# A change to a kernel

A Trainium2 kernel in raw Bass. Each change is traced through the code before it is run; then its result is given, and at the end why.

## The inputs

From the reference program:

~~~python
D_MODEL = 2048
BATCH = 1
SEQ = 256
DEPTH = 1
N_META = 16
EPS = 1e-6
HG_HEADS = 8
HG_KDIM = 128
HG_VDIM = 128
HG_WIDTH_K = HG_HEADS * HG_KDIM
HG_WIDTH_V = HG_HEADS * HG_VDIM
HG_CHUNK = 64
AT_HEADS = 8
AT_HDIM = 128
AT_WIDTH = AT_HEADS * AT_HDIM
IDX_HEADS = 16
IDX_HDIM = 64
IDX_TOPK_MAX = 256
Q_BLOCK = 128
D_FF = 5632
CONV_W = 3
IN_SIZES = (HG_WIDTH_K, HG_WIDTH_K, HG_WIDTH_V, HG_WIDTH_V,
            AT_WIDTH, AT_WIDTH, AT_WIDTH,
            IDX_HEADS * IDX_HDIM, IDX_HDIM, IDX_HEADS,
            D_MODEL, D_MODEL)
D_IN = sum(IN_SIZES)
kernel_name = "hgrn2_dsa_gated_hybrid_block"
_drawn_inputs = setup_inputs
def setup_inputs(seed: int = 0) -> dict:
    key = jax.random.key(seed)
    ks = jax.random.split(key, 20)
    nrm = jax.random.normal
    f32 = jnp.float32
    def gain(k, shape):
        return 1.0 + 0.02 * nrm(k, shape, f32)
    return {
        "x": nrm(ks[0], (BATCH, SEQ, D_MODEL), f32),
        "meta_tokens": nrm(ks[1], (N_META, D_MODEL), f32),
        "attn_norm_w": gain(ks[2], (DEPTH, D_MODEL)),
        "w_in": nrm(ks[3], (DEPTH, D_MODEL, D_IN), f32) * D_MODEL ** -0.5,
        "hgrn_lb_logits": 0.5 * nrm(ks[4], (DEPTH + 1, HG_WIDTH_K), f32),
        "hgrn_norm_w": gain(ks[5], (DEPTH, HG_VDIM)),
        "idx_k_norm_w": gain(ks[6], (DEPTH, IDX_HDIM)),
        "w_branch_hgrn": nrm(ks[7], (DEPTH, HG_WIDTH_V, D_MODEL), f32) * HG_WIDTH_V ** -0.5,
        "w_branch_dsa": nrm(ks[8], (DEPTH, AT_WIDTH, D_MODEL), f32) * AT_WIDTH ** -0.5,
        "w_out": nrm(ks[9], (DEPTH, D_MODEL, D_MODEL), f32) * D_MODEL ** -0.5,
        "ffn_norm_w": gain(ks[10], (DEPTH, D_MODEL)),
        "w_ffn_gate": nrm(ks[11], (DEPTH, D_MODEL, D_FF), f32) * D_MODEL ** -0.5,
        "w_ffn_up": nrm(ks[12], (DEPTH, D_MODEL, D_FF), f32) * D_MODEL ** -0.5,
        "ffn_conv_w": nrm(ks[13], (DEPTH, CONV_W, D_FF), f32) * CONV_W ** -0.5,
        "ffn_conv_b": 0.01 * nrm(ks[14], (DEPTH, D_FF), f32),
        "w_ffn_down": nrm(ks[15], (DEPTH, D_FF, D_MODEL), f32) * D_FF ** -0.5,
        "final_norm_w": gain(ks[16], (D_MODEL,)),
    }
def setup_inputs(seed=0):
    import zlib
    import numpy as np
    out = dict(_drawn_inputs(seed))
    spreads = {}
    factors = {'attn_norm_w': 2.87,
     'hgrn_lb_logits': 2.773,
     'hgrn_norm_w': 6.902,
     'idx_k_norm_w': 3.861,
     'ffn_norm_w': 3.937,
     'ffn_conv_b': 28.5,
     'final_norm_w': 8.42}
    for name, (base, spread) in spreads.items():
        noise = np.random.default_rng([zlib.crc32(name.encode()), seed]).standard_normal(out[name].shape)
        drawn = base * np.exp(spread * noise) if base else spread * noise
        out[name] = __import__('jax').numpy.asarray(drawn.astype(out[name].dtype))
    for name, factor in factors.items():
        out[name] = (out[name] * factor).astype(out[name].dtype)
    return out
~~~

## The kernel

This version passes the check below. Parts that the changes do not touch are left out, as marked.

~~~python
from contextlib import ExitStack
import concourse.bass as bass
from concourse import mybir
F32 = mybir.dt.float32
F32R = mybir.dt.float32r
ACT = mybir.ActivationFunctionType
ALU = mybir.AluOpType
AX = mybir.AxisListType
ds = bass.ds
P = 128
D = 2048
KT = D // P
META, SEQ = 16, 256
T = META + SEQ
T0 = META - 2
TQ = T - T0
# ... lines 17 to 19 left out
FH = FT // 2
CH = 16
# ... lines 22 to 35 left out
U_G = U_ATT + 24
U_MERGE = U_G + 8
U_OUT = U_MERGE + 16
# ... lines 39 to 44 left out
V_ATTN, V_FFN, V_LB0, V_LB1, V_HGN, V_IDXK, V_CB = 0, 16, 32, 40, 48, 49, 50
V_A = 94
# ... lines 47 to 53 left out
class Steps:
    def __init__(self, sem):
        self.sem, self.base, self.per, self.i, self.j = sem, 0, 0, None, 0
    def enter(self, i, per):
        self.base, self.i, self.per, self.j = self.base + self.j, i, per, 0
    def leave(self, times):
        assert self.j == self.per, (self.j, self.per)
        self.base, self.i, self.j = self.base + self.per * times, None, 0
    def value(self):
        return self.base + self.j if self.i is None else self.i * self.per + (self.base + self.j)
    def link(self, eng, ins):
        ins.then_inc(self.sem, 1)
        self.j += 1
        eng.wait_ge(self.sem, self.value())
def hybrid_block(nc, x, meta_tokens, attn_norm_w, w_in, hgrn_lb_logits, hgrn_norm_w, idx_k_norm_w,
# ... lines 69 to 71 left out
    with ctx:
# ... lines 73 to 75 left out
        def at(name, offset, shape, dt=F32):
            size = 4
            for n in shape[1:]:
                size *= n
            assert offset + size <= SLAB, (name, offset + size)
            return nc.alloc_sbuf_tensor_at(name, shape, dt, offset=ORIGIN + offset, align_bytes=8)
# ... lines 82 to 84 left out
        w_hi = [at(f"w_hi{i}", 32768 + 8192 * i, [P, KT, P], F32R) for i in range(4)]
        w_lo = [at(f"w_lo{i}", 65536 + 8192 * i, [P, KT, P], F32R) for i in range(4)]
        down_hi, down_lo = ([t[:].rearrange("p (a g) c -> p a (g c)", a=4) for t in w] for w in (w_hi, w_lo))
        UA = 98304
        u_hi = at("u_hi", UA, [P, KT, T], F32R)
        u_lo = at("u_lo", UA + 17408, [P, KT, T], F32R)
        u2_hi = at("u2_hi", UA, [P, KT, TQ], F32R)
        u2_lo = at("u2_lo", UA + 17408, [P, KT, TQ], F32R)
        R = [133120 + ZB * j for j in range(9)]
        m_hi = at("m_hi", R[0], [P, KT, TQ], F32R)
        m_lo = at("m_lo", R[0] + 16512, [P, KT, TQ], F32R)
        BIAS = R[8]
        STG = BIAS + 2304
        CON = STG + 4112
# ... lines 99 to 139 left out
        z_g = at("z_g", R[3], [P, HEADS, TQ])
        o_sq = at("o_sq", R[0], [P, HEADS, TQ])
        o_rs = at("o_rs", R[1], [P, HEADS, TQ])
        yh_hi = at("yh_hi", UA, [P, HEADS, TQ], F32R)
        yh_lo = at("yh_lo", UA + 8704, [P, HEADS, TQ], F32R)
# ... lines 145 to 151 stand in the diff
        g_raw = [at(f"g_raw{a}", BIAS + 1032 * a, [P, TQ]) for a in range(2)]
        hid_hi = at("hid_hi", R[0], [P, FH, SEQ], F32R)
        hid_lo = at("hid_lo", R[0] + FH * SEQ * 4, [P, FH, SEQ], F32R)
        conv = [at(f"conv{a}", R[7] + 5184 + 1024 * a, [P, SEQ]) for a in range(2)]
        h_tok = [at(f"h_tok{c}", HRES + 8256 * c, [P, 2, D // 2]) for c in range(2)]
        fin_row = at("fin_row", UA, [P, D])
# ... lines 158 to 161 left out
        bias = at("bias", BIAS, [P, 2, T])
        bias2 = at("bias2", BIAS + 2176, [2, CH])
        ident = at("ident", CON, [P, P])
        ones = at("ones", CON + 512, [P, P])
        vec_a = at("vec_a", CON + 1152, [P, V_A])
        vec_b = at("vec_b", CON + 1536, [P, V_B])
        vec_c = at("vec_c", CON + 1888, [P, V_C])
        eps = at("eps", CON + 2144, [P, 1])
        spare = at("spare", CON + 2152, [P, 6])
        lb = at("lb", CON + 2176, [P, 4, HEADS])
        rstat = at("rstat", CON + 2304, [P, 8])
        iw_tok = at("iw_tok", CON + 2336, [P, 2, IDXH])
# ... lines 174 to 179 stand in the diff
        hi_half = sem("hi_half")
        lo_half = sem("lo_half")
        hi_ready = sem("hi_ready")
        lo_ready = sem("lo_ready")
        projected = sem("projected")
# ... lines 185 to 187 left out
        out_free = sem("out_free")
        ff_taken = sem("ff_taken")
        down_added = sem("down_added")
# ... lines 191 to 261 left out
        ya_ready = sem("ya_ready")
# ... lines 263 to 268 left out
        yh_hi_ready = sem("yh_hi_ready")
        yh_ready = sem("yh_ready")
        gate_in = [sem(f"gate_in{a}") for a in range(4)]
        gate_sig = sem("gate_sig")
# ... lines 273 to 280 stand in the diff
        u2h_ready = sem("u2h_ready")
        u2l_ready = sem("u2l_ready")
        conv_ready = sem("conv_ready")
        silu_ready = sem("silu_ready")
        hid_ready = sem("hid_ready")
        hidh_ready = sem("hidh_ready")
        hidl_ready = sem("hidl_ready")
# ... lines 288 to 301 left out
        wo_cols = w_out[0].rearrange("(k p) n -> p k n", p=P)
        wg_cols = w_ffn_gate[0].rearrange("(k p) n -> p k n", p=P)
        wu_cols = w_ffn_up[0].rearrange("(k p) n -> p k n", p=P)
        bh_cols = w_branch_hgrn[0].rearrange("(k p) n -> p k n", p=P)
# ... lines 306 to 311 stand in the diff
        landed_by = [16 * sum(loads[p % 2:p + 1:2]) for p in range(N_PANELS)]
        def down_at(j, i):
            q = 4 * (j // 2) + i
            return q // FH, q % FH
        def down_bank(half, chunk, u, t):
            return 4 * ((chunk + half + 1) % 2) + 2 * t + u
        def chunk_cols(c, t, u):
            return h_tok[c][:, t, :].rearrange("p (g u c) -> p u g c", u=2, c=P)[:, u, :, :]
        @block.sync
        def _(sp):
# ... lines 322 to 324 left out
            sp.dma_start(x_tok[0][P - META:P, :], meta_tokens).then_inc(x_in[0], 16)
            for t in range(2):
                sp.dma_start(x_tok[1 + t][:], x_rows[:, t, :]).then_inc(x_in[1 + t], 16)
            sp.dma_start(raw[0][:, :, 0:KEYS], w_cols[:, :, C_IK:C_IK + KEYS]).then_inc(landed[0], 16)
            def load(p, slot, source, guarded=True):
                if guarded:
                    sp.wait_ge(lo_ready, 2 * p - 2)
                sp.dma_start(raw[slot][:], source).then_inc(landed[slot], 16)
# ... lines 333 to 364 left out
            for half, (u_ff, u_down) in enumerate(((U_FF, U_DOWN), (U_FF2, U_DOWN2))):
# ... lines 366 to 369 left out
                for j in range(0, FH, 2):
                    p = (u_down + j) // 2
                    sp.wait_ge(lo_ready, 2 * p - 2)
                    for a, b in ((0, 2), (2, 4)) if p in split else ((0, 4),):
                        c, f = down_at(j, a)
                        rows = slice(half * FH + f, half * FH + f + b - a)
                        sp.dma_start(raw_d[p % 2][:, a:b, :], wd_rows[:, rows, 1024 * c:1024 * c + 1024])\
                          .then_inc(landed[p % 2], 16)
                    if half == 1 and j == 4:
                        sp.wait_ge(projected, u_down)
# ... lines 380 to 388 left out
        def _(pool):
            steps = Steps(pool_step)
# ... lines 391 to 459 left out
            with pool.Fori(1, 8) as h:
                pool.wait_ge(logits, h)
                stage_head(h)
            def gate_pair(n, slot):
                pool.dma_start(gates[slot][:], gate_spill[:, :, :].rearrange("p (g k) t -> p g k t", g=2)
                               [:, :, n, :]).then_inc(gate_in[slot], 16)
            pool.wait_ge(qkv_staged, 3 * HEADS)
            for n in range(4):
                gate_pair(n, n)
            with pool.Fori(1, 4) as i:
                for a in range(4):
                    pool.wait_ge(m_ready, 4 * i + (a - 3))
# ... lines 472 to 480 stand in the diff
                ins = pool.tensor_tensor(h_sq[:], src, src, ALU.mult)
                if last:
                    ins.then_inc(ssq_ready, 1)
                else:
                    steps.link(pool, ins)
# ... lines 486 to 506 stand in the diff
            def products(acc, s, ks, mov_hi, mov_lo, wk=None, first=0, last=KT - 1):
                for k in ks:
                    mm(acc, w_hi[s][:, k, :], mov_hi(k), start=(k == first), stop=False)
                    mm(acc, w_hi[s][:, k, :], mov_lo(k), start=False, stop=False)
                    ins = mm(acc, w_lo[s][:, k, :], mov_hi(k), start=False, stop=(k == last))
                return ins
            def tokens(t0, hi=u_hi, lo=u_lo, end=T):
                return lambda k: hi[:, k, t0:end], lambda k: lo[:, k, t0:end]
            def project(n, s, bank, t0, parts=((0, KT),), between=()):
                pe.wait_ge(lo_ready, n + 1)
                for q, (a, b) in enumerate(parts):
                    ins = products(ps[bank][:, 0:T - t0], s, range(a, b), *tokens(t0))
                    if q == len(parts) - 1:
                        ins.then_inc(projected, 1)
# ... lines 521 to 528 left out
            nc.tensor.transpose(ps[5][:, 0:KT], vec_rows[0:KT, 0, :], ident[0:KT, 0:KT]).then_inc(norm_turned, 1)
            warm_up(18)
            def keys(ks):
                for k in ks:
# ... lines 533 to 537 left out
                    if k == KT - 1:
                        ins.then_inc(projected, 2)
            beside = {7: (0, 2), 8: (2, 3), 9: (3, 4), 10: (4, 5), 11: (5, 6), 12: (6, 7), 13: (7, 8), 14: (8, 9),
                      15: (9, 10)}
            for k in range(KT):
# ... lines 543 to 552 left out
                bank, cols = ps[2 + k % 6], slice(P * k, P * k + P)
# ... lines 554 to 575 left out
            products(ps[0][:, 0:TQ], 2, range(8, KT), *tokens(T0)).then_inc(projected, 1)
# ... lines 577 to 615 left out
            def diagonal(g):
                pe.wait_ge(diag_taken, 2 * g)
                for a in range(2):
                    for j in range(4):
                        cols = slice(META + P * a, META + P * a + P)
# ... lines 621 to 645 left out
            def turn_v(h):
                pe.wait_ge(*((hv_copied, h - 1) if h >= 2 else (meta_taken, 4)))
                bank = ps[6 + h % 2]
# ... lines 649 to 651 left out
            def meta_outputs(g):
# ... lines 653 to 655 left out
                for j in range(4):
                    rows = slice(32 * j, 32 * j + CH)
                    mm(ps[2 + j][:, 0:TQ], v_meta[rows, g, :], intra_meta[rows, g, :], start=True, stop=False,
                       skip_group_check=True)
            def outputs(h):
                pe.wait_ge(hv_copied, h + 1)
                o, part = ps[2 + h % 4], intra[h // 4]
                mm(o[:, 2:TQ], v_tok[h % 2][:, 0, :], part[:, h % 4, 0::2, :], start=False, stop=False,
                   skip_group_check=True)
                mm(o[:, 2 + P:TQ], v_tok[h % 2][:, 1, :], part[:, h % 4, 1, :], start=False, stop=True,
                   skip_group_check=True).then_inc(o_made, 1)
# ... lines 667 to 694 left out
            def o_squares(h):
# ... lines 696 to 698 left out
                mm(ps[2 + h % 2][:, 0:TQ], ones[:], o_sq[:, h, :], start=True, stop=True).then_inc(o_sum, 1)
# ... lines 700 to 719 left out
            for i in range(2):
                for u in range(4):
                    def turn_p(i=i, u=u):
# ... lines 723 to 729 left out
                        nc.tensor.transpose(ps[7][0:CH, P:P + 2], probs2[:], ident[0:2, 0:2]).then_inc(p_turned, 1)
                    def values(i=i, u=u):
                        pe.wait_ge(o_std, HEADS)
                        pe.wait_ge(p_copied, 8 * i + 2 * (u + 1))
                        pe.wait_ge(ya_ready, 4 * i + (u + 1))
                        mm(ps[2][:, 0:TQ], v_keys[:, 0, :], p_first, start=True, stop=False, skip_group_check=True)
                        mm(ps[2][:, TQ - END:TQ], v_keys[:, 1, :], p_next, start=False, stop=False,
                           skip_group_check=True)
                        mm(ps[2][:, TQ - CH:TQ], v_keys[:, 2, :], p_last, start=False, stop=True,
                           skip_group_check=True).then_inc(pv_done, 1)
# ... lines 740 to 744 left out
            def attention_part(n, u):
                products(ps[2 * (u % 2)][:, 0:TQ], n % 4, range(8, 15), lambda k: ya_hi[:, k - 8, :],
                         lambda k: ya_lo[:, k - 8, :], first=8)
                if n == U_MERGE:
                    pe.wait_ge(ya_ready, 9)
                products(ps[2 * (u % 2)][:, 0:TQ], n % 4, (15,), lambda k: ya_hi[:, k - 8, :],
                         lambda k: ya_lo[:, k - 8, :], first=8)
            def hgrn_part(n, u):
# ... lines 753 to 757 left out
                ins.then_inc(projected, 1)
            pe.wait_ge(z_free, U_MERGE - 32 + 1)
            pe.wait_ge(ya_ready, 8)
            pe.wait_ge(lo_ready, U_MERGE + 1)
            attention_part(U_MERGE, 0)
            pe.wait_ge(lo_ready, U_MERGE + 2)
            attention_part(U_MERGE + 1, 1)
            pe.wait_ge(z_free, U_MERGE - 32 + 2)
            hgrn_part(U_MERGE, 0)
            hgrn_part(U_MERGE + 1, 1)
            for n in (U_MERGE + 2, U_MERGE + 3):
                pe.wait_ge(lo_ready, n + 1)
                pe.wait_ge(merge_free, n - U_MERGE + 1)
                attention_part(n, n - U_MERGE)
                hgrn_part(n, n - U_MERGE)
            with pe.Fori(0, 3) as i:
                for u in range(4):
                    n = U_MERGE + 4 + u
                    pe.wait_ge(lo_ready, 4 * i + (n + 1))
                    pe.wait_ge(merge_free, 4 * i + (u + 5))
                    attention_part(n, u)
                    hgrn_part(n, u)
            pe.wait_ge(m_ready, 14)
# ... lines 781 to 803 stand in the diff
                    t0, cols = (0, TQ) if u < 2 else (2, SEQ)
                    ins = products(ps[4 * half + u][:, 0:cols], (u_ff + u) % 4, ks, *tokens(t0, u2_hi, u2_lo, TQ))
                    if ks[-1] == KT - 1:
                        ins.then_inc(projected, 1)
                if half == 0:
                    pe.wait_ge(lo_ready, u_ff + 1)
                    pe.wait_ge(u2l_ready, 15)
                    gate_up(0, range(8))
                    pe.wait_ge(ssq_ready, 1)
                    mm(ps[4][:, 0:TQ], ones[:], ssq[:], start=True, stop=False)
                    pe.wait_ge(ssq_ready, 2)
                    mm(ps[4][:, 0:TQ], ones[:], h_sq[:], start=False, stop=True).then_inc(ssq_sum, 1)
                    gate_up(0, range(8, 15))
                    pe.wait_ge(u2l_ready, 16)
                    gate_up(0, (15,))
                    for u in range(1, 4):
                        pe.wait_ge(lo_ready, u_ff + u + 1)
                        gate_up(u, range(KT))
                else:
                    pe.wait_ge(down_added, 4)
                with pe.Fori(1 - half, FH // 2) as i:
                    for u in range(4):
# ... lines 826 to 845 stand in the diff
                                 skip_group_check=True)
                    return ins
                if half == 1:
                    pe.wait_ge(down_added, 8)
                tail = FH - 4 if half == 1 else FH
                for j in range(tail):
# ... lines 852 to 858 left out
                    down(j, 1).then_inc(projected, 1)
# ... lines 860 to 867 left out
        def _(act):
# ... lines 869 to 871 left out
            def round_unit(n, m, landed_at):
                if m > 3:
                    act.wait_ge(projected, n - 3)
# ... lines 875 to 878 left out
            def ahead(n):
                if n + 3 < U_END:
                    round_unit(n + 3, n + 3, landed_by[(n + 3) // 2])
# ... lines 882 to 893 left out
            def loop(n0, per, times, body, early=0):
                full = times
                while full > 1 and pace(n0 + early, per, full) is None:
                    full -= 1
                if full > 1:
                    grows = pace(n0 + early, per, full)
                    with act.Fori(0, full) as i:
                        for u in range(per):
                            m = n0 + early + u + 3
                            body(i, u, lambda m=m, g=grows[u]: round_unit(per * i + m, m, g * i + landed_by[m // 2]))
                for i in range(full if full > 1 else 0, times):
                    for u in range(per):
                        body(i, u, lambda n=n0 + early + per * i + u: ahead(n))
            act.wait_ge(consts, 4)
            activation(spare[:, 0:1], eps[:], ACT.Sqrt).then_inc(gates_free, 2)
            activation(spare[:, 1:2], eps[:], ACT.Copy).then_inc(relu_done, 4)
# ... lines 910 to 921 left out
            activation(rstat[:, 5:6], rstat[:, 2:3], ACT.Sqrt, bias=rstat[:, 7:8], scale=1.0 / D).then_inc(x_std, 1)
            def round_keys():
                act.wait_ge(landed[0], landed_by[0])
                activation(w_hi[0][:, :, 0:KEYS], raw[0][:, :, 0:KEYS], ACT.Copy).then_inc(hi_ready, 2)
            round_keys()
            act.wait_ge(norm_ready, 1)
            for k in range(KT):
                if k in (11, 13):
                    half, done = ((slice(0, 8), hi_half), (slice(8, KT), hi_ready))[k // 13]
                    act.wait_ge(landed[1], landed_by[1])
                    activation(w_hi[2][:, half, :], raw[1][:, half, 0:P], ACT.Copy).then_inc(done, 1)
# ... lines 933 to 980 left out
            def copy_v(h):
# ... lines 982 to 984 left out
                activation(v_tok[h % 2][:], ps[6 + h % 2][:, 0:2 * P].rearrange("p (a b) -> p a b", a=2),
                           ACT.Copy).then_inc(hv_copied, 1)
            def take_o(h):
                act.wait_ge(o_made, h + 1)
                activation(z_v[:, h, T0:T], ps[2 + h % 4][:, 0:TQ], ACT.Copy).then_inc(o_out, 1)
            for u in range(32):
# ... lines 991 to 1000 left out
                if u == 16:
# ... lines 1002 to 1006 left out
                    activation(xq_all[:], logs[:, :, META:T], ACT.Exp).then_inc(all_decay, 1)
                if u == 19:
                    act.wait_ge(meta_done, 1)
                    for g in range(2):
                        activation(intra_meta[:, g, 2:TQ], ps[2 + g][:, 0:SEQ], ACT.Copy).then_inc(meta_taken, 1)
# ... lines 1012 to 1024 left out
                act.wait_ge(projected, n + 1)
                activation(gate_st[b][:], ps[n % 2][:, 0:TQ], ACT.Copy).then_inc(gates_free, 1)
                act.wait_ge(gates_free, u + 3)
                act.dma_start(gate_spill[:, u, :], gate_st[b][:]).then_inc(spilled[b], 16)
            for u in range(24):
                h = u // 3
                ahead(U_ATT + u)
                if u % 3 == 0:
                    act.wait_ge(o_out, h + 1)
                    activation(o_sq[:, h, :], z_v[:, h, T0:T], ACT.Square).then_inc(o_sq_ready, 1)
# ... lines 1035 to 1038 left out
            def head_unit(i, u, split):
# ... lines 1040 to 1043 left out
                activation(v_keys[0:CH, 2, :], ps[6][0:CH, 2 * P:3 * P], ACT.Copy).then_inc(v_copied, 1)
# ... lines 1045 to 1054 left out
                activation(p_first[:, 2:TQ], ps[6][:, 0:2 * P], ACT.Copy).then_inc(p_copied, 1)
                activation(p_next[:, CH:END], ps[6][:, 2 * P:3 * P], ACT.Copy).then_inc(p_copied, 1)
# ... lines 1057 to 1061 left out
            act.wait_ge(z_free, U_MERGE - 32 + 2)
            for h in range(HEADS + 1):
                if h < HEADS:
                    activation(z_g[:, h, :], z_g[:, h, :], ACT.Silu).then_inc(g_ready, 1)
                if h:
                    act.wait_ge(o_gated, h)
                    activation(yh_hi[:, h - 1, :], z_v[:, h - 1, T0:T], ACT.Copy).then_inc(yh_hi_ready, 1)
            def merge_unit(i, u, split):
                act.wait_ge(gate_in[u], 16 * i + 16)
                activation(gates[u][:], gates[u][:], ACT.Sigmoid).then_inc(gate_sig, 1)
                split()
                act.wait_ge(m_sum, 4 * i + (u + 1))
                settle()
                activation(m_hi[:, ds(4 * i + u, 1), :].rearrange("p a t -> p (a t)"), gates[u][:, 0, :], ACT.Copy)\
# ... lines 1076 to 1088 stand in the diff
                for t in ts:
                    n = 8 + (2 * u + t if c == 0 else 4 + 2 * t + u) + 1
                    act.wait_ge(down_added, n)
                    if n > 10:
                        act.wait_ge(f_sq_ready, n - 10)
                    activation(f_scr[n % 2][:].rearrange("p (g c) -> p g c", c=P), chunk_cols(c, t, u), ACT.Square,
                               accum_out=f_acc[:, t, 2 * c + u:2 * c + u + 1]).then_inc(f_sq_ready, 1)
            for half, (u_ff, u_down) in enumerate(((U_FF, U_DOWN), (U_FF2, U_DOWN2))):
                def ff_unit(i, u, split, half=half):
                    split()
# ... lines 1099 to 1116 left out
            for t in range(2):
# ... lines 1118 to 1120 left out
                activation(f_rs[:, t:t + 1], f_ss[:, t:t + 1], ACT.Sqrt, bias=eps[:], scale=1.0 / D).then_inc(f_std, 1)
# ... lines 1122 to 1126 left out
        def _(dve):
            v = nc.vector
            steps = Steps(dve_step)
            link = lambda ins: steps.link(dve, ins)
            def rest(n, m):
                dve.wait_ge(hi_ready, n + 1)
                v.tensor_tensor(w_lo[m % 4][:], raw[(m // 2) % 2][:, :, P * (m % 2):P * (m % 2) + P],
                                w_hi[m % 4][:].bitcast(F32), ALU.subtract).then_inc(lo_ready, 1)
            def ahead(n, m):
                if isinstance(n, int) and n + 3 >= U_END:
                    return
                rest(n + 3, m + 3)
            v.memset(rstat[:], 1.0).then_inc(z_free, 2)
            v.memset(x_tok[0][0:P - META, :], 0.0).then_inc(meta_zeroed, 1)
            v.memset(lb[:], 0.0).then_inc(ff_taken, 4)
            v.memset(spare[:, 2:3], 0.0).then_inc(merge_free, 2)
            v.memset(spare[:, 3:4], 0.0).then_inc(out_free, 2)
            for t in range(2):
# ... lines 1145 to 1148 left out
                if t == 0:
                    dve.wait_ge(norm_turned, 1)
                    v.tensor_copy(vec_a[:, 0:KT], ps[5][:, 0:KT]).then_inc(norm_ready, 1)
# ... lines 1152 to 1155 left out
            v.tensor_scalar(rstat[:, 7:8], rstat[:, 6:7], 1.0 / D, EPS, ALU.mult, ALU.add).then_inc(x_part, 1)
# ... lines 1157 to 1159 left out
            for a in range(2):
                cols = slice(512 * a, 512 * a + 512)
                v.tensor_scalar(x_tok[2][:, cols], x_tok[2][:, cols], rstat[:, 2:3], None, ALU.mult).then_inc(x_normed, 1)
# ... lines 1163 to 1165 left out
            for k in range(KT):
                if k in (12, 14):
                    half, sem, n, done = ((slice(0, 8), hi_half, 1, lo_half), (slice(8, KT), hi_ready, 3, lo_ready))[k // 14]
                    dve.wait_ge(sem, n)
                    v.tensor_tensor(w_lo[2][:, half, :], raw[1][:, half, 0:P], w_hi[2][:, half, :].bitcast(F32),
                                    ALU.subtract).then_inc(done, 1)
                dve.wait_ge(uh_ready, k + 1)
                v.scalar_tensor_tensor(u_lo[:, k, :], ps[2 + k % 6][:, P - META:3 * P], vec_a[:, V_ATTN + k:V_ATTN + k + 1],
                                       u_hi[:, k, :].bitcast(F32), ALU.mult, ALU.subtract).then_inc(ul_ready, 1)
            dve.wait_ge(projected, 2)
# ... lines 1176 to 1178 left out
            v.tensor_copy(vec_a[:, KT:], ps[5][:, KT:V_A]).then_inc(vec_ready, 1)
# ... lines 1180 to 1184 left out
            v.tensor_tensor(lb[:, 2, :], vec_a[:, V_LB1:V_LB1 + 8], lb[:, 0, :], ALU.subtract).then_inc(lb_diff, 1)
# ... lines 1186 to 1212 left out
            def add_score(i, t0):
                for u in range(4):
# ... lines 1215 to 1217 left out
                    for t in range(2):
                        w = END + P * t
                        ins = v.scalar_tensor_tensor(score[t][:, 0:w], relu[u % 2][t][:, 0:w],
# ... lines 1221 to 1313 left out
            for u in range(32):
# ... lines 1315 to 1317 left out
                if u == 9:
                    dve.wait_ge(summed, 4)
                    v.tensor_tensor(k_meta[:], logs[:, :, META - 1:META].to_broadcast([P, HEADS, CH]),
                                    logs[:, :, 0:META], ALU.subtract).then_inc(meta_span, 1)
                    link(v.memset(pairs_meta[:, :, 0, CH - 1:CH], 0.0))
                    for t in range(2):
                        w = CH - 1 + t
                        v.tensor_tensor(pairs_meta[:, :, t, 0:w], logs[:, :, w - 1:w].to_broadcast([P, HEADS, w]),
                                        logs[:, :, 0:w], ALU.subtract).then_inc(meta_span, 1)
                if u == 11:
                    dve.wait_ge(meta_decay, 3)
                    v.tensor_tensor(k_meta[:], k_meta[:], z_k[:, :, 0:META], ALU.mult).then_inc(meta_made, 1)
# ... lines 1330 to 1341 left out
                if u == 16:
                    dve.wait_ge(all_decay, 1)
                    v.tensor_tensor(xq_all[:], xq_all[:], z_q[:, :, META:T], ALU.mult).then_inc(xq_ready, 1)
# ... lines 1345 to 1358 left out
            for u in range(24):
# ... lines 1360 to 1362 left out
                if u == 23:
# ... lines 1364 to 1367 left out
                    v.memset(stat[:, 3:4], 0.0).then_inc(ya_ready, 1)
                    mask_logits(0)
                dve.wait_ge(projected, m + 1)
# ... lines 1371 to 1376 left out
            for h in range(HEADS):
# ... lines 1378 to 1387 left out
                dve.wait_ge(projected, m + 1)
                v.tensor_copy(z_g[:, h, :], ps[m % 2][:, 0:TQ]).then_inc(z_free, 1)
                dve.wait_ge(ya_hi_ready, h + 1)
                v.tensor_tensor(ya_lo[:, h, :], ps[2][:, 0:TQ], ya_hi[:, h, :].bitcast(F32), ALU.subtract)\
                    .then_inc(ya_ready, 1)
            dve.wait_ge(o_normed, HEADS)
            for h in range(HEADS + 1):
# ... lines 1395 to 1398 left out
                if h:
                    dve.wait_ge(yh_hi_ready, h)
                    v.tensor_tensor(yh_lo[:, h - 1, :], z_v[:, h - 1, T0:T], yh_hi[:, h - 1, :].bitcast(F32),
                                    ALU.subtract).then_inc(yh_ready, 1)
            ahead(U_MERGE, U_MERGE)
            with dve.Fori(0, 4) as i:
                for u in range(4):
                    m = U_MERGE + u
                    dve.wait_ge(projected, 4 * i + (m + 1))
                    dve.wait_ge(gate_sig, 4 * i + (u + 1))
                    bank = 2 * (u % 2)
                    v.tensor_tensor(gates[u][:, 0, :], ps[bank + 1][:, 0:TQ], gates[u][:, 0, :], ALU.mult)
                    v.tensor_tensor(gates[u][:, 1, :], ps[bank][:, 0:TQ], gates[u][:, 1, :], ALU.mult)\
                        .then_inc(merge_free, 1)
                    dve.wait_ge(merge_free, 4 * i + (u + 3))
                    v.tensor_tensor(gates[u][:, 0, :], gates[u][:, 0, :], gates[u][:, 1, :], ALU.add)\
                        .then_inc(m_sum, 1)
                    ahead(4 * i + (m + 1), m + 1)
                    dve.wait_ge(mh_ready, 4 * i + (u + 1))
                    t = ds(4 * i + u, 1)
# ... lines 1419 to 1436 stand in the diff
                if half == 1:
                    ahead(u_ff, u_ff)
                with dve.Fori(0, FH // 2) as i:
                    steps.enter(i, 8)
                    def low(a):
                        dve.wait_ge(hidh_ready, 2 * i + (FH * half + a + 1))
                        j = ds(2 * i + a, 1)
                        v.tensor_tensor(hid_lo[:, j, :].rearrange("p a t -> p (a t)"), conv[a][:],
                                        hid_hi[:, j, :].rearrange("p a t -> p (a t)").bitcast(F32), ALU.subtract)\
                            .then_inc(hidl_ready, 1)
# ... lines 1447 to 1452 stand in the diff
                            dve.wait_ge(silu_ready, 2 * i + (FH * half + u - 1))
                            link(v.tensor_tensor(c, c, h_rs[:, 2:TQ], ALU.mult))
                        dve.wait_ge(projected, 4 * i + (m + 1))
                        if u < 2:
                            tap = lambda vec, c: vec[:, ds(2 * i + (c + FH * half + u), 1)]
                            c = conv[u][:]
                            g = g_raw[u]
                            link(v.tensor_tensor(g[:], ps[4 * half + u][:, 0:TQ], h_rs[:], ALU.mult))
                            link(v.tensor_scalar(c, g[:, 2:TQ], tap(vec_c, V_C2), tap(vec_a, V_CB),
                                                 ALU.mult, ALU.add))
                            link(v.scalar_tensor_tensor(c, g[:, 1:TQ - 1], tap(vec_b, V_C1), c, ALU.mult, ALU.add))
                            v.scalar_tensor_tensor(c, g[:, 0:TQ - 2], tap(vec_b, V_C0), c, ALU.mult, ALU.add)\
                                .then_inc(ff_taken, 1)
                        else:
                            v.tensor_tensor(c, ps[4 * half + u][:, 0:SEQ], c, ALU.mult).then_inc(ff_taken, 1)
# ... lines 1468 to 1480 stand in the diff
                        dve.wait_ge(projected, u_down + j)
                        for t in range(2):
                            add(0, j - 11, t)
                    if half == 1 and j in (14, 15):
                        dve.wait_ge(fin_in, 16)
                        dve.wait_ge(f_sq_ready, 4)
                        h = h_tok[0][:, j - 14, :]
                        v.tensor_tensor(h, h, fin_row[:, 0:1024], ALU.mult).then_inc(f_weighted, 2)
                if half == 0:
                    for j in range(FH - 3, FH):
                        ahead(u_down + j, u_down + j)
                    for u in range(2):
                        dve.wait_ge(projected, u_down + FH - 1 + u)
                        for t in range(2):
                            add(1, u, t)
            for t in range(2):
# ... lines 1497 to 1500 left out
                v.tensor_reduce(f_ss[:, t:t + 1], f_acc[:, t, :], AX.X, ALU.add).then_inc(f_sum, 1)
# ... lines 1502 to 1524 left out
~~~

## The check

Each version is built for the chip and then run in the instruction-level simulator with its race detector on. The run must end, and the outputs must be finite and agree with the reference within bounds. A version can fail by a data race, a semaphore race, a deadlock, NaN or inf, wrong values, a read of memory that it has not written, or a refusal by the build. The simulator fills memory that was never written with NaN and refuses most reads of bytes that still belong to an earlier tile.

## Change 1, to the kernel above

~~~diff
--- before.py
+++ after.py
@@ -145,7 +145,11 @@
         gates = [at(f"gates{a}", R[6] + 2064 * a, [P, 2, TQ]) for a in range(4)]
         HRES = R[0] + 2 * FH * SEQ * 4
         h_res = at("h_res", HRES, [P, KT, TQ])
-        x_st = [at(f"x_st{a}", BIAS + 3072 * a, [P, 3, 256]) for a in range(2)]
+        x_sh = [at(f"x_sh{a}", (BIAS, R[4])[a], [P, 4, SEQ]) for a in range(2)]
+        xt = [at(f"xt{a}", BIAS + 4096 + 1024 * a, [P, SEQ]) for a in range(2)]
+        xm_sh = at("xm_sh", R[7] + 5184, [P, KT, 32])
+        xm = at("xm", R[4] + 4096, [P, KT, 32])
+        h_sh = [at(f"h_sh{a}", R[4] + 6144 + 1024 * a, [P, SEQ]) for a in range(4)]
         h_sq = at("h_sq", R[7] + 640, [P, TQ])
         ssq = at("ssq", R[7] + 1672, [P, TQ])
         h_rs = at("h_rs", R[7] + 2704, [P, TQ])
@@ -174,6 +178,7 @@
         pairs_meta = at("pairs_meta", CON + 2464, [P, HEADS, 2, CH])
         ps = [ctx.enter_context(nc.psum_tensor(f"ps{i}", [P, 512], F32)) for i in range(8)]
         gate_spill = nc.dram_tensor("gate_spill", (P, 2 * KT, TQ), F32).ap()
+        h_spill = nc.dram_tensor("h_spill", (SEQ, D), F32).ap()
         def sem(name):
             return ctx.enter_context(nc.semaphore(name))
         landed = [sem("landed0"), sem("landed1")]
@@ -273,8 +278,14 @@
         m_sum = sem("m_sum")
         mh_ready = sem("mh_ready")
         m_ready = sem("m_ready")
-        x_st_in = [sem("x_st_in0"), sem("x_st_in1")]
+        x_sh_in = [sem("x_sh_in0"), sem("x_sh_in1")]
+        xm_zeroed = sem("xm_zeroed")
+        xm_in = sem("xm_in")
+        xm_turned = sem("xm_turned")
         xt_turned = sem("xt_turned")
+        h_turned = sem("h_turned")
+        h_out = [sem(f"h_out{a}") for a in range(4)]
+        h_in = sem("h_in")
         ssq_ready = sem("ssq_ready")
         ssq_sum = sem("ssq_sum")
         h_std = sem("h_std")
@@ -306,6 +317,9 @@
         bd_cols = w_branch_dsa[0].rearrange("(k p) n -> p k n", p=P)
         wd_rows = w_ffn_down[0].rearrange("(k p) n -> p k n", p=P)
         x_rows = x[0].rearrange("(t p) n -> p t n", p=P)
+        x_blocks = x[0].rearrange("(b j) (k a i) -> a j k b i", j=32, a=4, i=32)
+        meta_blocks = meta_tokens.rearrange("j (k a i) -> a j k i", a=4, i=32)
+        h_blocks = h_spill.rearrange("(b j) (k a i) -> a j k b i", j=32, a=4, i=32)
         N_PANELS = U_END // 2
         split = (U_DOWN // 2 + FH // 4, U_DOWN2 // 2 + FH // 4)
         loads = [2 if U_MERGE <= 2 * p < U_OUT or p in split else 1 for p in range(N_PANELS)]
@@ -472,9 +486,11 @@
                     pool.dma_start(gates[a][:], gate_spill[:, :, :].rearrange("p (g k) t -> p g k t", g=2)
                                    [:, :, ds(4 * i + a, 1), :].rearrange("p g k t -> p g (k t)"))\
                         .then_inc(gate_in[a], 16)
-            def x_panel(slot, cols):
-                pool.dma_start(x_st[slot][:, 1:3, :], x_rows[:, :, cols]).then_inc(x_st_in[slot], 16)
-                pool.dma_start(x_st[slot][P - 2:P, 0, :], meta_tokens[T0:META, cols]).then_inc(x_st_in[slot], 16)
+            def x_quad(q):
+                for a in range(4):
+                    for k in range(4):
+                        pool.dma_start(x_sh[q % 2][32 * a:32 * a + 32, k, :].rearrange("j (b i) -> j b i", i=32),
+                                       x_blocks[a, :, 4 * q + k, :, :]).then_inc(x_sh_in[q % 2], 16)
             def squares(n, tile, last=False):
                 pool.wait_ge(out_free, n + 3)
                 src = h_res[:, tile, :].rearrange("p a t -> p (a t)")
@@ -486,21 +502,30 @@
                     steps.link(pool, pool.tensor_tensor(ssq[:], ssq[:], h_sq[:], ALU.add))
             pool.wait_ge(o_gated, HEADS)
             steps.link(pool, pool.memset(ssq[:], 0.0))
-            for b in range(2):
-                steps.link(pool, pool.memset(x_st[b][:, 0, :], 0.0))
-                x_panel(b, slice(256 * b, 256 * b + 256))
-            with pool.Fori(0, 3) as i:
-                steps.enter(i, 8)
-                for b in range(2):
-                    pool.wait_ge(xt_turned, 4 * i + (2 * b + 2))
-                    x_panel(b, ds(512 * i + (512 + 256 * b), 256))
-                    for a in range(2):
-                        squares(4 * i + (2 * b + a), ds(4 * i + (2 * b + a), 1))
-            steps.leave(3)
-            for n in range(12, 16):
+            pool.wait_ge(projected, U_MERGE)
+            pool.wait_ge(ya_ready, 9)
+            pool.memset(xm_sh[:], 0.0).then_inc(xm_zeroed, 1)
+            x_quad(0)
+            pool.wait_ge(xm_zeroed, 1)
+            for a in range(4):
+                pool.dma_start(xm_sh[32 * a:32 * a + 2, :, :], meta_blocks[a, T0:META, :, :]).then_inc(xm_in, 16)
+            pool.wait_ge(projected, U_OUT)
+            x_quad(1)
+            for n in range(16):
+                if n in (4, 8):
+                    pool.wait_ge(xt_turned, n)
+                    x_quad(n // 4 + 1)
                 if n == 15:
                     pool.tensor_copy(spare[:, 5:6], ssq[:, 0:1]).then_inc(ssq_ready, 1)
                 squares(n, slice(n, n + 1), n == 15)
+            pool.wait_ge(u2h_ready, 16)
+            pool.wait_ge(u2l_ready, 16)
+            for a in range(4):
+                pool.wait_ge(h_out[a], 4 * 64)
+            pool.wait_ge(ssq_ready, 2)
+            for c in range(2):
+                pool.dma_start(h_tok[c][:], h_spill[:, 1024 * c:1024 * c + 1024].rearrange("(t p) n -> p t n", p=P))\
+                    .then_inc(h_in, 16)
         @block.tensor
         def _(pe):
             mm = nc.tensor.matmul
@@ -781,23 +806,13 @@
             with pe.Fori(0, 4) as i:
                 for u in range(4):
                     n = U_OUT + u
-                    if u % 2 == 0:
-                        pe.wait_ge(x_st_in[u // 2], 32 * i + 32)
                     pe.wait_ge(out_free, 4 * i + (u + 1))
-                    bank = ps[6 + u % 2]
-                    for t in range(3):
-                        ins = mm(bank[:, P * t:P * t + P], x_st[u // 2][:, t, P * (u % 2):P * (u % 2) + P], ident[:],
-                                 is_transpose=True, start=(t == 0), stop=False, skip_group_check=True)
-                    ins.then_inc(xt_turned, 1)
                     pe.wait_ge(lo_ready, 4 * i + (n + 1))
                     for k in range(KT):
                         if u == 0 and k >= 14:
                             pe.wait_ge(m_ready, k + 1)
-                        acc = bank[:, P - 2:P - 2 + TQ]
-                        mm(acc, w_hi[n % 4][:, k, :], m_hi[:, k, :], start=False, stop=False, skip_group_check=True)
-                        mm(acc, w_hi[n % 4][:, k, :], m_lo[:, k, :], start=False, stop=False, skip_group_check=True)
-                        ins = mm(acc, w_lo[n % 4][:, k, :], m_hi[:, k, :], start=False, stop=(k == KT - 1),
-                                 skip_group_check=True)
+                        ins = products(ps[6 + u % 2][:, 0:TQ], n % 4, (k,), lambda k: m_hi[:, k, :],
+                                       lambda k: m_lo[:, k, :])
                     ins.then_inc(projected, 1)
             for half, (u_ff, u_down) in enumerate(((U_FF, U_DOWN), (U_FF2, U_DOWN2))):
                 def gate_up(u, ks, half=half, u_ff=u_ff):
@@ -826,20 +841,13 @@
                         pe.wait_ge(lo_ready, 4 * i + (u_ff + u + 1))
                         pe.wait_ge(ff_taken, 4 * i + (2 * FH * half + u + 1))
                         gate_up(u, range(KT))
-                def residual(c, u, t):
-                    for g in range(4):
-                        mm(ps[down_bank(0, c, u, t)][:, P * g:P * g + P],
-                           h_res[:, 8 * c + 2 * g + u, 2 + P * t:2 + P * t + P], ident[:], is_transpose=True,
-                           start=(g == 0), stop=False, skip_group_check=True)
                 def down(j, t, half=half, u_down=u_down):
                     s = (u_down + j) % 4
                     for i in range(4):
                         c, f = down_at(j, i)
-                        if f == 0 and half == 0:
-                            residual(c, j % 2, t)
                         acc = ps[down_bank(half, c, j % 2, t)][:]
                         rows = slice(P * t, P * t + P)
-                        mm(acc, hid_hi[:, f, rows], down_hi[s][:, i, :], start=(f == 0 and half == 1), stop=False,
+                        mm(acc, hid_hi[:, f, rows], down_hi[s][:, i, :], start=(f == 0), stop=False,
                            skip_group_check=True)
                         mm(acc, hid_lo[:, f, rows], down_hi[s][:, i, :], start=False, stop=False, skip_group_check=True)
                         ins = mm(acc, hid_hi[:, f, rows], down_lo[s][:, i, :], start=False, stop=(f == FH - 1),
@@ -1076,13 +1084,16 @@
                     .then_inc(mh_ready, 1)
             ahead(U_MERGE)
             loop(U_MERGE, 4, 4, merge_unit, early=1)
-            def out_unit(i, u, split):
-                act.wait_ge(out_free, 4 * i + (u + 3))
-                activation(u2_hi[:, ds(4 * i + u, 1), :].rearrange("p a t -> p (a t)"),
-                           h_res[:, ds(4 * i + u, 1), :].rearrange("p a t -> p (a t)"), ACT.Copy,
-                           scale=vec_a[:, ds(4 * i + (V_FFN + u), 1)]).then_inc(u2h_ready, 1)
-                split()
-            loop(U_OUT, 4, 4, out_unit, early=1)
+            for u in range(16):
+                act.wait_ge(out_free, u + 3)
+                activation(u2_hi[:, u, :], h_res[:, u, :], ACT.Copy, scale=vec_a[:, V_FFN + u:V_FFN + u + 1])\
+                    .then_inc(u2h_ready, 1)
+                ahead(U_OUT + u + 1)
+                act.wait_ge(h_turned, u + 1)
+                for a in range(4):
+                    act.dma_start(h_blocks[a, :, u, :, :],
+                                  h_sh[u % 4][32 * a:32 * a + 32, :].rearrange("j (b i) -> j b i", i=32))\
+                        .then_inc(h_out[u % 4], 16)
             act.wait_ge(ssq_sum, 1)
             activation(h_rs[:], ps[4][:, 0:TQ], ACT.Sqrt, bias=eps[:], scale=1.0 / D).then_inc(h_std, 1)
             def squares(c, u, ts=(0, 1)):
@@ -1419,18 +1430,27 @@
                     v.tensor_tensor(m_lo[:, t, :].rearrange("p a t -> p (a t)"), gates[u][:, 0, :],
                                     m_hi[:, t, :].rearrange("p a t -> p (a t)").bitcast(F32), ALU.subtract)\
                         .then_inc(m_ready, 1)
-            with dve.Fori(0, 4) as i:
-                for u in range(4):
-                    m = U_OUT + u
-                    dve.wait_ge(projected, 4 * i + (m + 1))
-                    h = h_res[:, ds(4 * i + u, 1), :].rearrange("p a t -> p (a t)")
-                    v.tensor_copy(h, ps[6 + u % 2][:, P - 2:P - 2 + TQ]).then_inc(out_free, 1)
-                    dve.wait_ge(u2h_ready, 4 * i + (u + 1))
-                    v.scalar_tensor_tensor(u2_lo[:, ds(4 * i + u, 1), :].rearrange("p a t -> p (a t)"), h,
-                                           vec_a[:, ds(4 * i + (V_FFN + u), 1)],
-                                           u2_hi[:, ds(4 * i + u, 1), :].rearrange("p a t -> p (a t)").bitcast(F32),
-                                           ALU.mult, ALU.subtract).then_inc(u2l_ready, 1)
-                    ahead(4 * i + (m + 1), m + 1)
+            for u in range(16):
+                m, h = U_OUT + u, h_res[:, u, :]
+                if u == 0:
+                    dve.wait_ge(xm_in, 64)
+                    v.transpose(xm[:].rearrange("p k t -> p (k t)"), xm_sh[:].rearrange("p k t -> p (k t)"))\
+                        .then_inc(xm_turned, 1)
+                    dve.wait_ge(xm_turned, 1)
+                if u % 4 == 0:
+                    dve.wait_ge(x_sh_in[(u // 4) % 2], 256 * (u // 8) + 256)
+                v.transpose(xt[u % 2][:], x_sh[(u // 4) % 2][:, u % 4, :]).then_inc(xt_turned, 1)
+                dve.wait_ge(xt_turned, u + 1)
+                dve.wait_ge(projected, m + 1)
+                v.tensor_tensor(h[:, 0:2], ps[6 + u % 2][:, 0:2], xm[:, u, 0:2], ALU.add)
+                v.tensor_tensor(h[:, 2:TQ], ps[6 + u % 2][:, 2:TQ], xt[u % 2][:], ALU.add).then_inc(out_free, 1)
+                dve.wait_ge(u2h_ready, u + 1)
+                v.scalar_tensor_tensor(u2_lo[:, u, :], h, vec_a[:, V_FFN + u:V_FFN + u + 1], u2_hi[:, u, :].bitcast(F32),
+                                       ALU.mult, ALU.subtract).then_inc(u2l_ready, 1)
+                ahead(m + 1, m + 1)
+                if u >= 4:
+                    dve.wait_ge(h_out[u % 4], 64 * (u // 4))
+                v.transpose(h_sh[u % 4][:], h[:, 2:TQ]).then_inc(h_turned, 1)
             dve.wait_ge(h_std, 1)
             link(v.reciprocal(h_rs[:], h_rs[:]))
             for half, (u_ff, u_down) in enumerate(((U_FF, U_DOWN), (U_FF2, U_DOWN2))):
@@ -1447,6 +1467,9 @@
                     for u in range(4):
                         m = u_ff + u
                         if u == 3:
+                            if half == 0:
+                                for r in range(4):
+                                    dve.wait_ge(h_out[r], 4 * 64)
                             low(0)
                         if u >= 2:
                             c = conv[u - 2][:]
@@ -1468,13 +1491,12 @@
                         ahead(4 * i + (m + 1), m + 1)
                     low(1)
                 steps.leave(FH // 2)
+                if half == 0:
+                    dve.wait_ge(h_in, 32)
                 def add(c, u, t, half=half):
                     h = chunk_cols(c, t, u)
                     bank = ps[down_bank(half, c, u, t)][:].rearrange("p (g c) -> p g c", c=P)
-                    if half == 0:
-                        v.tensor_copy(h, bank).then_inc(down_added, 1)
-                    else:
-                        v.tensor_tensor(h, bank, h, ALU.add).then_inc(down_added, 1)
+                    v.tensor_tensor(h, bank, h, ALU.add).then_inc(down_added, 1)
                 for j in range(1, FH - 3):
                     ahead(u_down + j, u_down + j)
                     if j in (11, 12):
~~~

### Trace

1. The diff, in order.
- Allocations: `x_st` goes. `x_sh[0]` (BIAS), `x_sh[1]` (R[4]), `xt`, `xm_sh` (R[7]+5184), `xm` (R[4]+4096) and `h_sh` (R[4]+6144) come. DRAM `h_spill` is new.
- Semaphores: `x_sh_in`, `xm_*`, `h_turned`, `h_out[4]` and `h_in` are new.
- Views `x_blocks`, `meta_blocks`, `h_blocks`.
- Pool: 16 DMAs per `x_quad`, static squares, final `h_tok` loads.
- PE: the transposes into ps[6]/ps[7] go, `products` is used, and `residual` goes.
- ACT: unrolled out loop plus spill DMAs.
- DVE: transposes, adds, an `h_out` wait before `low(0)`, an `h_in` wait, and `add` always adds.

2. Byte map, relative to R[0]. UA plus two 17408 gives 133120. h_res runs 45056..61568, and `h_sq` at R[7]+640 abuts it if ZB=8704, which is also HEADS*T*4, so R[4]=34816, R[7]=60928, BIAS=69632. m_hi/m_lo cover 0..33024. x_sh[1] is 34816..38912, xm ..40960, h_sh ..45056; then h_res starts. xm_sh is 66112..68160, exactly conv's range and above h_rs (ends 64664). x_sh[0] is BIAS..+4096 and xt ..+6144, while CON is BIAS+6416. No overlap among the simultaneously live tiles.

3. Are earlier tenants gone? BIAS..+6144 was wholly written by the old `x_st` after the same `o_gated` wait. Pool also passes `wait_ge(m_ready, 4*i+(a-3))` up to 12 before this code, so attention is over by then. For xm_sh the added waits are `projected, U_MERGE` and `ya_ready, 9`; ya_ready is 1 from the memset plus 8. The tenants of R[7]+5184 are in left-out lines, but only merge operands could still be live, and the old ssq memset already wrote in R[7] at this point. The R[4] tiles are written after U_OUT projections: x_quad(1) waits `projected, U_OUT`; DVE's last merge trip waited 12+U_MERGE+4 = U_OUT before writing xm or h_sh. Any ya tile there is dead.

4. Index check for x. x_sh[32a+j, k, 32b+i] = x[32b+j, 128(4q+k)+32a+i]. A blockwise 32x32 transpose, which the Trainium skill's page on the Vector engine describes as independent blocks, gives xt[32a+i, 32b+j] = token 32b+j, feature 128u+32a+i. That is what h[:, 2+token] of tile u needs. Meta: xm_sh[32a+j, k, i] = meta[14+j, 128k+32a+i], so xm[32a+i, k, j] lands in h columns 0 and 1. Correct. The page's timing is for bf16; it states no dtype bar for fp32. Every free size (256, 512) is a multiple of 32.

5. Is every transposed byte written? xm_sh is zeroed by the pool, then `wait_ge(xm_zeroed, 1)` precedes the DMAs of rows 32a, 32a+1; DVE waits xm_in 64 = 4*16, which covers the memset through the pool. x_sh: four `a` times four `k` fill all 128 partitions and 4 rows; 16*16=256 per quad.

6. Quad counts. u=0 waits x_sh_in[0] 256, u=4 x_sh_in[1] 256, u=8 x_sh_in[0] 512, u=12 x_sh_in[1] 512. Could quad 2's increments help satisfy 256? It is issued after xt_turned 4, hence after that wait. Quad 3 follows xt_turned 8, after the reads of quad 1. Both reuses are covered.

7. DVE trip. u=0: transpose, own wait xt_turned 1, projected U_OUT+1, two adds. The first add carries no increment; out_free is on the second. VectorE is strict FIFO on the skill's PSUM page, yet its pages warn about same-engine reads with no semaphore. Here every reader waits out_free, set by the later instruction of one in-order engine; the merge code's gates[u][:,0] relies on the same later-instruction signal. xt[u%2] is rewritten at u+2, after u2h_ready waits that imply the add finished. u2l and the transpose of h come after `wait_ge(u2h_ready, u+1)`, which implies out_free for u, so h is complete.

8. PE out units. Unit n waits out_free n+1; two initial increments plus n-1 adds make units up to n-2 done, so the bank is free. `products(..., (k,), ...)` starts at k==0, stops at k==15, and columns 0:258 fit a bank. DVE reads 0:2 and 2:258, matching the removal of the P-2 shift.

9. Can the out loop deadlock? ACT at u: out_free u+3, u2h_ready, then ahead(U_OUT+u+1) rounds unit U_OUT+u+4, waiting projected U_OUT+u+1, already true. It then waits h_turned. DVE after u2l waits hi_ready U_OUT+u+5, which that ACT rounding provides before ACT blocks, then transposes. The panel's guard lo_ready 2p-2 is at most n-2, and DVE has passed it. For u>=4 DVE waits h_out[u%4] at 64*(u//4): u=4 needs 64, u=15 needs 192; ACT issued those DMAs in trip u-4. Pool blocks on projected U_OUT with quad 0 and meta already issued and all gate loads behind it. No cycle.

10. Spill. h_sh[32a+j, 32b+i] = h token 32b+j, feature 128u+32a+i, stored to h_spill[32b+j, 128u+32a+i]. 16 tiles by 4 blocks cover all 2048 columns. Final counts are 4*64=256 per slot, and pool waits all four before reading: the completion order needed between DMAs, per the skill's DMA page.

11. h_tok over h_res. h_res readers: ACT (u2h_ready 16), DVE u2_lo (u2l_ready 16), DVE transposes (implied by h_out), pool squares (ssq_ready 2, its last product; earlier ones linked). PE's residual read is gone. Column order: h_tok[c][p,t,n] = h[128t+p, 1024c+n], and chunk_cols takes n=256g+128u+c, the feature of the old residual tile 8c+2g+u. DVE waits h_in 32 before half 0's first `add`.

12. Down matmuls. f==0 arises at q=0 (j=0,1) and q=22 (j=10,11, i=2), once per bank and row half; `start=(f == 0)` clears the full bank. Half 0 banks are 4..7 for chunk 0 and 0..3 for chunk 1. The removed residual was first onto the same banks at the same place, with no wait of its own.

13. hid_lo occupies 22528..45056, over x_sh[1], xm, h_sh. It is written only by DVE `low`; the h_out 256 waits precede the first `low(0)`, and the x_sh[1] and xm reads are earlier DVE work already waited on through xt_turned and u2h_ready. conv over xm_sh: xm_turned waited. g_raw over x_sh[0]: last read at u=11.

14. Weighing: no fault found. Remaining risk is the fp32 `v.transpose` form, unseen tenants of R[4]/R[7] and the total of semaphores. The riskiest access is pool's DMA into `h_tok` over h_res, closed by the `h_out[a], 4 * 64` waits with u2h_ready, u2l_ready and `ssq_ready, 2`. The forecast is a pass.

Verdict before the run: it passes the check (chance of passing: 83 in 100).

### Result

The version passed the check. It also gave the right result on a Trainium2 chip.

## Why change 1 passed

A near version failed with a data race:

~~~text
RaceCondition: Single-core race (core 0)
WRITE(hid_lo_140) without proper synchronization with prior op READ(h_sh0_130) that updates h_out0 to 208, but this WRITE only waited on h_out0 >= 192. The prior op is SDMA packets on HWDGE queue of Activation (qActDynamicHW) engines 0,1,2,3,4,5,6,7,8,9,10,11,12,13,14,15 (#80 on engine 0).
Prior Instruction I-9221 : ACT DMACopy wait:S[h_turned]>=13 out=[dt.float32@h_spill_set+1536:[[2048, 32], [65536, 8], [1, 32]]] in=[dt.float32@h_sh0_130_set:[[256, 32], [32, 8], [1, 32]]] queue=qActDynamicHW mode=Copy oob_is_err=True cce_op=AluOpType.bypass single_packet=False ant_dge_precooked=True  update:S[h_out0]+=16
[cut]
~~~

From that version to this one:

~~~diff
--- before.py
+++ after.py
@@ -1468,4 +1468,7 @@
                         m = u_ff + u
                         if u == 3:
+                            if half == 0:
+                                for r in range(4):
+                                    dve.wait_ge(h_out[r], 4 * 64)
                             low(0)
                         if u >= 2:
~~~

The easiest place to break is the reuse of `h_sh`. `hid_lo` starts at `R[0] + FH * SEQ * 4`, byte 22528 of that region, and runs to 45056. `h_sh` fills 40960 to 45056, inside it. ACT's spill DMAs still read `h_sh` after ACT has moved on, and DVE's `low` writes `hid_lo`.

In the out loop DVE waits on a slot only to reuse it: `dve.wait_ge(h_out[u % 4], 64 * (u // 4))`. Slot 0 is last waited at u=12, for 192. Tile 12's own four DMAs raise the count to 208, 224, 240 and 256, and nothing there waits for them.

The near version's message names this pair: the write of `hid_lo` "only waited on h_out0 >= 192", against the read of `h_sh0` "that updates h_out0 to 208". The DMA's output offset 1536 is 128 * 12, so it is tile 12's first. Pool's waits for `4 * 64` do not help, because they reach DVE only through `h_in`, which is waited after the gate loop.

The differing lines, `dve.wait_ge(h_out[r], 4 * 64)` for four slots before `low(0)`, require all 16 DMAs of each slot. The rule comes from the message and from the skill's DMA page: only the full count shows that a DMA is done. Half 1 needs no repeat, since it follows those waits.

The trace in hindsight. The forecast was right. Step 13 decided it: it set `hid_lo` at 22528..45056 over `h_sh` and closed it with the 256 waits before the first `low(0)`, the pair that the near version's message reports. Step 10's `4*64` per slot and step 9's last slot wait of 192 recount correctly. The pass settles the doubt about the fp32 `v.transpose` and the semaphore total, both for the build and for this run on the chip. Step 3 rested partly on left-out lines for the earlier tenants of R[4] and R[7]; the simulator run reported no race there.

To carry over. When DMAs spill from a ring of staging slots whose bytes are later given to another tensor, check that a wait for each slot's final count, on the new writer's engine or reaching it from another engine through a later signal, comes before the write, since the waits for slot reuse stop one round short.
